# A change to a kernel

A Trainium2 kernel in raw Bass. Each change is traced through the code before it is run; then its result is given, and at the end why.

## The inputs

From the reference program:

~~~python
D_MODEL = 1024
BATCH = 1
SEQ = 512
DEPTH = 2
CHUNK = 64
EPS = 1e-6
HEAD_DIM = 64
A_HEADS = 8
A_KV_HEADS = 2
A_WINDOW = 128
A_WIN_CHUNKS = A_WINDOW // CHUNK
A_WIDTH = A_HEADS * HEAD_DIM
N_BUCKETS = 32
MAX_DISTANCE = 128
R_HEADS = 4
R_QK_DIM = 64
R_V_DIM = 128
R_WIDTH = R_HEADS * R_V_DIM
S_HEADS = 8
S_HEAD_DIM = 64
S_D_INNER = S_HEADS * S_HEAD_DIM
S_STATE = 64
S_GROUPS = 2
S_CONV = 4
S_XBC = S_D_INNER + 2 * S_GROUPS * S_STATE
D_MIX = A_WIDTH + R_WIDTH + S_D_INNER
IN_SPLITS = (A_HEADS * HEAD_DIM, A_KV_HEADS * HEAD_DIM, A_KV_HEADS * HEAD_DIM,
             R_HEADS * R_QK_DIM, R_HEADS * R_QK_DIM, R_WIDTH, R_WIDTH,
             S_D_INNER, S_XBC, S_HEADS)
D_IN = sum(IN_SPLITS)
FFN_DIM = 2816
FFN_CONV = 3
kernel_name = 'hybrid_swa_retention_ssd_convffn'
_drawn_inputs = setup_inputs
def setup_inputs(seed: int = 0) -> dict:
    key = jax.random.key(seed)
    ks = jax.random.split(key, 20)
    f32 = jnp.float32
    def nrm(k, shape, s):
        return jax.random.normal(k, shape, f32) * s
    x = nrm(ks[0], (BATCH, SEQ, D_MODEL), 1.0)
    w_in = nrm(ks[1], (DEPTH, D_MODEL, D_IN), D_MODEL ** -0.5)
    w_out = nrm(ks[2], (DEPTH, D_MIX, D_MODEL), D_MIX ** -0.5)
    norm_mix_g = 1.0 + nrm(ks[3], (DEPTH, D_MODEL), 0.02)
    norm_ffn_g = 1.0 + nrm(ks[4], (DEPTH, D_MODEL), 0.02)
    final_norm_g = 1.0 + nrm(ks[5], (D_MODEL,), 0.02)
    rel_bias = nrm(ks[6], (N_BUCKETS, A_HEADS), 0.5)
    attn_sinks = nrm(ks[7], (DEPTH, A_HEADS), 0.5)
    ret_gn_g = 1.0 + nrm(ks[8], (DEPTH, R_WIDTH), 0.02)
    ssm_conv_w = nrm(ks[9], (DEPTH, S_CONV, S_XBC), S_CONV ** -0.5)
    ssm_conv_b = nrm(ks[10], (DEPTH, S_XBC), 0.01)
    dt0 = jnp.exp(jax.random.uniform(ks[11], (DEPTH, S_HEADS), f32, math.log(1e-3), math.log(1e-1)))
    ssm_dt_bias = dt0 + jnp.log(-jnp.expm1(-dt0))
    ssm_A_log = jnp.log(jax.random.uniform(ks[12], (DEPTH, S_HEADS), f32, 1.0, 16.0))
    ssm_D = 1.0 + nrm(ks[13], (DEPTH, S_HEADS), 0.1)
    ssm_norm_g = 1.0 + nrm(ks[14], (DEPTH, S_D_INNER), 0.02)
    ffn_w_up = nrm(ks[15], (DEPTH, D_MODEL, 2 * FFN_DIM), D_MODEL ** -0.5)
    ffn_conv_w = nrm(ks[16], (DEPTH, FFN_CONV, FFN_DIM), FFN_CONV ** -0.5)
    ffn_conv_b = nrm(ks[17], (DEPTH, FFN_DIM), 0.01)
    ffn_w_down = nrm(ks[18], (DEPTH, FFN_DIM, D_MODEL), FFN_DIM ** -0.5)
    return {'x': x, 'w_in': w_in, 'w_out': w_out, 'norm_mix_g': norm_mix_g,
            'norm_ffn_g': norm_ffn_g, 'final_norm_g': final_norm_g, 'rel_bias': rel_bias,
            'attn_sinks': attn_sinks, 'ret_gn_g': ret_gn_g, 'ssm_conv_w': ssm_conv_w,
            'ssm_conv_b': ssm_conv_b, 'ssm_dt_bias': ssm_dt_bias, 'ssm_A_log': ssm_A_log,
            'ssm_D': ssm_D, 'ssm_norm_g': ssm_norm_g, 'ffn_w_up': ffn_w_up,
            'ffn_conv_w': ffn_conv_w, 'ffn_conv_b': ffn_conv_b, 'ffn_w_down': ffn_w_down}
def setup_inputs(seed=0):
    import zlib
    import numpy as np
    out = dict(_drawn_inputs(seed))
    spreads = {}
    factors = {'norm_ffn_g': 2.763,
     'final_norm_g': 19.777,
     'attn_sinks': 184.208,
     'ret_gn_g': 5.254,
     'ssm_conv_b': 5.392,
     'ssm_norm_g': 3.806,
     'ffn_conv_b': 8.0,
     'rel_bias': 2.868}
    for name, (base, spread) in spreads.items():
        noise = np.random.default_rng([zlib.crc32(name.encode()), seed]).standard_normal(out[name].shape)
        drawn = base * np.exp(spread * noise) if base else spread * noise
        out[name] = __import__('jax').numpy.asarray(drawn.astype(out[name].dtype))
    for name, factor in factors.items():
        out[name] = (out[name] * factor).astype(out[name].dtype)
    return out
~~~

## The kernel

This version passes the check below. Parts that the changes do not touch are left out, as marked.

~~~python
import math
import concourse.bass as bass
from concourse import mybir
from contextlib import ExitStack
DEPTH = 2
D, S, P = 1024, 512, 128
KD = D // P
FFN = 2816
FT = FFN // P
HALVES = ((0, 12), (12, 10))
BLK = 128
NB = S // BLK
CH = 64
NCH = S // CH
EPS = 1e-6
NEG = -1e30
TINY = 1e-30
SLOTS = 4
POOL_SQUARES = 2
FIRST_LOADS = "x0 w0 x1 x2 x3 w1 x4 x5 w2 x6 x7 w3".split()
U_CONV, U_K, U_V, U_Q, U_RK, U_RQ, U_RV = (0, 1, 2, 3, 5, 7), 4, 6, 8, 12, 14, 16
GROUP = 4
U_Z, U_RG = (20, 21, 22, 23), (24, 25, 26, 27)
N_IN = 28
U_OUT = N_IN
U_UP = [U_OUT + 24, 0]
U_DN = [U_UP[0] + 2 * HALVES[0][1], 0]
U_UP[1] = U_DN[0] + 8
U_DN[1] = U_UP[1] + 2 * HALVES[1][1]
N_UNITS = U_DN[1] + 8
N_EV = N_UNITS - 2
def unit_tiles():
    return [8] * N_IN + [4] * 24 + [8] * 24 + [12] * 8 + [8] * 20 + [10] * 8
# ... lines 34 to 43 left out
            at, k = at + m, k + m
            pack_end[(at - 1) // 4] = n
        units.append(runs)
        unit_end.append(n)
    return units, unit_end, [pack_end[i] for i in range(at // 4)], n
SEGS, UNIT_END, PACK_END, N_SEGS = segments()
N_PACKS = len(PACK_END)
SEG0 = 5
SCHEDULE = (
    "G0 G1 G2 G3 NORM U0 DT U1 U2 TK U3 TT D4 DTB D5 DTC D6 D7 CM D8 BC TOL D9 SA0 D10 D11 SB0 SA1 D12 D13 SB1 SA2 D14 D15 "
    "SB2 SA3 D16 D17 SB3 RV0 AS0 D18 RV1 AX0 D19 RV2 AT0 AS1 D20 RV3 AX1 AV0 D21 AT1 AS2 D22 AX2 AV1 "
    "SN0 D23 SX0 AT2 AS3 D24 AX3 AV2 SN1 D25 SX1 D26 AT3 RP0 D27 AV3 RP1 D28 RP2 D29 RP3 D30 RA0 D31 "
    "RB0 RA1 D32 RB1 RA2 D33 RB2 RA3 D34 RB3 D35 RN0 D36 D37 RX0 D38 RX1 D39 RN1 D40 D41 RX2 D42 RX3 "
    "D43 D44 D45 D46 D47 D48 D49 D50 D51"
).split()
def step_of(name):
    head = name.rstrip("0123456789")
    return head, int(name[len(head):]) if len(name) > len(head) else 0
BANKS = {
    "NORM": (5,), "DT": (5,), "TK": (4,), "CM": (4, 5), "BC": (0, 2, 3), "SA": (0,), "SB": (1, 4, 5),
    "AS": (0, 1, 4), "AT": (2, 3), "AV": (2,), "RP": (4,), "RV": (5,), "SN": (4,),
    "RA": (0, 1, 2), "RB": (3, 4, 5), "RN": (0, 1),
}
def bank_uses():
    count, number = [0] * 6, {}
    for name in SCHEDULE + ["FNORM"]:
        head, idx = step_of(name)
        banks = (5,) if name == "FNORM" else BANKS.get(head, ())
        for i, b in enumerate(banks):
            if idx == NB - 1 and (head, b) in (("SB", 1), ("RB", 5)):
                continue
            number[(name, i)] = count[b]
            count[b] += 1
    return number, count
BANK_USE, BANK_TOTAL = bank_uses()
ACT_LINKS = 5
DVE_LINKS = 82
KB = 256
OFF = {}
def lay(name, at, size):
    OFF[name] = (at, at + size)
    return at + size
# ... lines 86 to 104 left out
ARENA = _a
# ... lines 106 to 120 left out
def build(nc, a, out):
    f32, f32r = mybir.dt.float32, mybir.dt.float32r
    ALU, ACT, AX = mybir.AluOpType, mybir.ActivationFunctionType, mybir.AxisListType
    with ExitStack() as ctx:
        def sb(name, shape, dt=f32):
            return ctx.enter_context(nc.sbuf_tensor(name, shape, dt))
        def sem(name):
            return ctx.enter_context(nc.semaphore(name))
# ... lines 129 to 133 left out
        wdt_raw = sb("wdt_raw", [P, DEPTH * 64])
        wdt_g = sb("wdt_g", [P, KD, 32])
        arena = sb("arena", [P, ARENA])
        rstd, ssq = sb("rstd", [P, S]), sb("ssq", [P, S])
        sq = sb("sq", [P, 2, S])
# ... lines 139 to 142 left out
        consts, par = pieces(c_all, CONSTS), pieces(p_all, PARAMS)
        ident, ones, center, perm = (consts[n] for n in ("ident", "ones", "center", "perm"))
# ... lines 145 to 147 left out
        bias = sb("bias", [P, 4, P])
# ... lines 149 to 151 left out
        scratch = nc.dram_tensor("rel_scratch", (8, 64 * 192), f32, kind="Internal").ap()
        cum_rows = nc.dram_tensor("cum_rows", (8, S), f32, kind="Internal").ap()
        exp_rows = nc.dram_tensor("exp_rows", (8, S), f32, kind="Internal").ap()
        def ar(name, *dims):
            lo, hi = OFF[name]
            v = arena[:, lo:hi]
            if len(dims) == 1:
                return v.rearrange("p (a b) -> p a b", a=dims[0])
            if len(dims) == 2:
                return v.rearrange("p (a b c) -> p a b c", a=dims[0], b=dims[1])
            return v
# ... lines 163 to 183 left out
        dense = [ctx.enter_context(nc.psum_tensor(f"dense{i}", [P, 512], f32)) for i in range(2)]
        M = [ctx.enter_context(nc.psum_tensor(f"mix{i}", [P, 512], f32)) for i in range(6)]
        raw_loaded = [sem(f"raw_loaded{i}") for i in range(SLOTS)]
        hi_ready, lo_ready = sem("w_hi_ready"), sem("w_lo_ready")
        run_done = sem("run_done")
        evac, group_evac = sem("unit_evacuated"), sem("group_unit_evacuated")
        m_ready = [sem(f"mix{i}_ready") for i in range(6)]
        m_free = [sem(f"mix{i}_free") for i in range(6)]
        x_loaded, c_loaded = [sem(f"x_loaded{o}") for o in range(KD)], sem("consts_loaded")
        p_loaded, rel_loaded = sem("params_loaded"), sem("rel_loaded")
        rows_done, cum_written = sem("rows_done"), sem("cum_written")
        bc_loaded = [sem(f"bc_loaded{i}") for i in range(2)]
        ec_loaded = [sem(f"ec_loaded{i}") for i in range(2)]
        h_hi_ready, h_lo_ready = sem("h_hi_ready"), sem("h_lo_ready")
        sq_ready, ssq_added, rstd_ready = sem("sq_ready"), sem("ssq_added"), sem("rstd_ready")
        pool_sq_ready = sem("pool_sq_ready")
        dchain, achain = sem("vector_chain"), sem("scalar_chain")
        wdt_ready, dts_done, dt_in = sem("wdt_ready"), sem("dts_done"), sem("dt_in")
        conv_summed, conv_done = sem("conv_summed"), sem("conv_done")
        dt_exp, dt_one, dt_ln, dt_done = sem("dt_exp"), sem("dt_one"), sem("dt_ln"), sem("dt_done")
        wdec_in, wdec_exp, cdec_done = sem("wdec_in"), sem("wdec_exp"), sem("cdec_done")
        l_in, l_exp, lm_done = sem("l_in"), sem("l_exp"), sem("lm_done")
        cbm_done = sem("cbm_done")
        cs_done, h_done = sem("cs_done"), sem("h_state_done")
        z_silu, yg_done, z_sq, z_sum = sem("z_silu"), sem("yg_done"), sem("z_sq"), sem("z_summed")
        grs, gn_done, s_hi, s_lo = sem("group_rs"), sem("group_normed"), sem("ssd_hi"), sem("ssd_lo")
        lg_in, lg_exp, p_done = sem("lg_in"), sem("lg_exp"), sem("p_done")
# ... lines 211 to 221 left out
        def bank(b, parts):
            return M[b][:, :].rearrange("p (a c) -> p a c", a=parts)
        def ready(name, i, l):
            return l * BANK_TOTAL[BANKS_OF(name)[i]] + BANK_USE[(name, i)] + 1
        @block.sync
        def _(sp):
            sp.dma_start(p_all[:, :], a["params"]).then_inc(p_loaded, 16)
            sp.dma_start(ar("relh")[0:32, :], a["rel"]).then_inc(rel_loaded, 16)
            for name in FIRST_LOADS:
                i = int(name[1:])
                if name[0] == "x":
                    sp.dma_start(x[:, i, :], a["xT"][i]).then_inc(x_loaded[i], 16)
                else:
                    sp.dma_start(w_raw[:, i, :], a["w"][i]).then_inc(raw_loaded[i], 16)
            sp.dma_start(wdt_raw[:, :], a["wdt"]).then_inc(c_loaded, 16)
            sp.dma_start(c_all[:, :], a["consts"]).then_inc(c_loaded, 16)
            def spread_bias():
                sp.wait_ge(relt_ready, 1)
                sp.dma_start(scratch.rearrange("h (q r) -> h q r", r=192)[:, :, 0:191],
                             relt.unsqueeze(1).broadcast_to([8, CH, 191])).then_inc(rel_written, 16)
            def biases():
                sp.wait_ge(rel_written, 16)
                for h in range(8):
                    t, hh = h // 2, h % 2
                    shear = scratch[h:h + 1, 63:63 + CH * 191].rearrange("o (q r) -> (o q) r", r=191)
                    sp.dma_start(bias[64 * hh:64 * hh + 64, t, :], shear[:, 0:P]).then_inc(bias_loaded, 16)
            for l in range(DEPTH):
                def weights(g0, g1):
                    with sp.Fori(g0, g1) as i:
                        for s in range(SLOTS):
                            sp.wait_ge(lo_ready, i * SLOTS + (l * N_PACKS + SLOTS + s + 1))
                            sp.dma_start(w_raw[:, s, :], a["w"][i * SLOTS + (l * N_PACKS + SLOTS + s)])\
                                .then_inc(raw_loaded[s], 16)
                def spread(n):
                    c = slice(BLK * n, BLK * n + BLK)
                    sp.dma_start(lms[:, n % 2].rearrange("p g j s -> p (g j) s"),
                                 cum_rows[:, c].unsqueeze(0).broadcast_to([P, 8, BLK])).then_inc(bc_loaded[n % 2], 16)
                    if n:
                        for g in range(2):
                            sp.dma_start(css[64 * g:64 * g + 64, n % 2],
                                         exp_rows[4 * g:4 * g + 4, c].unsqueeze(0).broadcast_to([64, 4, BLK]))\
                                .then_inc(ec_loaded[n % 2], 16)
# ... lines 264 to 269 left out
                weights(2, 5)
                sp.wait_ge(rows_done, l + 1)
                sp.wait_ge(m_free[5], ready("CM", 1, l) + 1)
                for i, rows in enumerate((cum_rows, exp_rows)):
                    for b in range(NB):
                        sp.dma_start(rows[:, BLK * b:BLK * b + BLK], crows[32 * b:32 * b + 8, i, :])\
                            .then_inc(cum_written, 16)
                sp.wait_ge(cum_written, (l + 1) * (16 * 2 * NB))
                spread(0)
                spread(1)
                weights(5, 7)
                sp.wait_ge(m_ready[4], ready("SB0", 1, l))
                sp.wait_ge(m_ready[5], ready("SB0", 2, l))
                spread(2)
                weights(7, 8)
                sp.wait_ge(m_ready[4], ready("SB1", 1, l))
                sp.wait_ge(m_ready[5], ready("SB1", 2, l))
                spread(3)
                weights(8, N_PACKS // SLOTS)
            for o in range(KD):
                sp.wait_ge(y_ready, o + 1)
                sp.dma_start(out[o], yt[:, o, :]).then_inc(stored, 16)
            sp.wait_ge(stored, 16 * KD)
        @block.gpsimd
        def _(pool):
            nc.gpsimd.memset(tok[:, :], 0.0).then_inc(lo_ready, SLOTS)
            def low(s, pack):
                pool.wait_ge(hi_ready, pack + 1)
                nc.gpsimd.tensor_tensor(w_lo[:, s, :], w_raw[:, s, :], w_hi[:, s, :].bitcast(f32),
                                        ALU.subtract).then_inc(lo_ready, 1)
            for o in range(POOL_SQUARES):
                pool.wait_ge(x_loaded[o], 16)
                nc.gpsimd.tensor_tensor(ssq[:, :] if o == 0 else sq[:, o % 2, :], x[:, o, :], x[:, o, :],
                                        ALU.mult).then_inc(pool_sq_ready, 1)
                low(o, o)
            for s in range(POOL_SQUARES, SLOTS):
                low(s, s)
            def lows(l, g0, g1):
                with pool.Fori(g0, g1) as i:
                    for s in range(SLOTS):
                        low(s, l * N_PACKS + s + i * SLOTS)
            with pool.Fori(0, DEPTH) as l:
                at = 1
                for n in range(2):
                    g = (SEGS[U_Z[2 * n + 1] + 2][-1][0] + 1) // SLOTS
                    lows(l, at, g)
                    at = g
                    pool.wait_ge(z_sq, l * 4 + 2 * n + 2)
                    nc.gpsimd.tensor_tensor(sq[:, 0, :], sq[:, 0, :], sq[:, 1, :], ALU.add).then_inc(z_sum, 1)
                lows(l, at, N_PACKS // SLOTS)
                with pool.If(l < DEPTH - 1):
                    for s in range(SLOTS):
                        low(s, l * N_PACKS + (N_PACKS + s))
        @block.scalar
        def _(act):
            links = [0]
            base = [0]
            def link(ins):
                links[0] += 1
                ins.then_inc(achain, 1)
                act.wait_ge(achain, base[0] + links[0])
            def high_tile(e, o):
                nc.scalar.activation(h_hi[:, o, :], x[:, o, :], ACT.Copy,
                                     scale=gcol(e, o)).then_inc(h_hi_ready, 1)
            def square_tile(e, o):
                if o >= 3:
                    act.wait_ge(ssq_added, e * 7 + o - 2)
                dst = ssq[:, :] if o == 0 else sq[:, o % 2, :]
                nc.scalar.activation(dst, x[:, o, :], ACT.Square).then_inc(sq_ready, 1)
            def norm_tile(e, o, l_evac):
                act.wait_ge(evac, l_evac)
                high_tile(e, o)
                square_tile(e, o)
            def rms(e, name, l):
                act.wait_ge(m_ready[5], ready(name, 0, l))
                nc.scalar.activation(rstd[:, :], M[5][:, :], ACT.Ln, scale=1.0 / D,
                                     bias=par["eps"][:, 0:1]).then_inc(m_free[5], 1)
                act.wait_ge(m_free[5], ready(name, 0, l) + 1)
                nc.scalar.activation(rstd[:, :], rstd[:, :], ACT.Exp, scale=-0.5).then_inc(rstd_ready, 1)
            def gcol(e, o):
                return par["g"][:, bass.ds(e * KD + o, 1)]
            nc.scalar.preload_act_table(ACT.Exp)
            act.wait_ge(p_loaded, 16)
            def first_square(o):
                if o >= KD - 2:
                    act.wait_ge(ssq_added, 1)
                dst = sq[:, o % 2, :] if o >= KD - 2 else sq0[:, o, :]
                nc.scalar.activation(dst, x[:, o, :], ACT.Square).then_inc(sq_ready, 1)
            for name in FIRST_LOADS:
# ... lines 359 to 365 left out
                if i >= POOL_SQUARES and name[0] == "x":
                    first_square(i)
            act.wait_ge(c_loaded, 16 * N_CONST_LOADS)
            with act.Fori(0, DEPTH) as l:
                base[0] = l * ACT_LINKS
                links[0] = 0
                packs = [SLOTS]
                def hi_pack(slot, group, free):
                    act.wait_ge(raw_loaded[slot], (l * (N_PACKS // SLOTS) + group + 1) * 16)
                    act.wait_ge(run_done, l * N_SEGS + (SEG0 + free))
                    nc.scalar.activation(w_hi[:, slot, :], w_raw[:, slot, :], ACT.Copy).then_inc(hi_ready, 1)
                def hi_to(last):
                    while packs[0] <= last:
                        p = packs[0]
                        hi_pack(p % SLOTS, p // SLOTS, PACK_END[p - SLOTS])
                        packs[0] += 1
                def conv_silu(n):
                    t = U_CONV.index(n)
                    dst = bcT[:, t, :] if t < 2 else xs[:, t - 2, :]
                    act.wait_ge(conv_summed, l * 6 + t + 1)
                    nc.scalar.activation(dst, dst, ACT.Silu).then_inc(conv_done, 1)
                def split_from(dst, src, done):
                    nc.scalar.activation(dst, src, ACT.Copy).then_inc(done, 1)
# ... lines 389 to 543 left out
        def _(dve):
            V = nc.vector
            links = [0]
            base = [0]
            def link(ins):
                links[0] += 1
                ins.then_inc(dchain, 1)
                dve.wait_ge(dchain, base[0] + links[0])
            def gcol(e, o):
                return par["g"][:, bass.ds(e * KD + o, 1)]
            for i in range(6):
                V.memset(rstd[:, i:i + 1], 0.0).then_inc(m_free[i], 1)
            V.memset(rstd[:, 6:7], 0.0).then_inc(evac, 2)
            V.memset(rstd[:, 7:8], 0.0).then_inc(sq_ready, POOL_SQUARES)
            for i in range(2):
                link(V.memset(pad[:, i, 0:3], 0.0))
            link(V.memset(wdt_g[:, :, :], 0.0))
            dve.wait_ge(relt_mm, 1)
            V.tensor_copy(relt, dense[0][0:8, 0:191]).then_inc(relt_ready, 1)
            dve.wait_ge(p_loaded, 16)
            def low_tile(e, o):
                dve.wait_ge(h_hi_ready, e * 8 + o + 1)
                V.scalar_tensor_tensor(h_lo[:, o, :], x[:, o, :], gcol(e, o), h_hi[:, o, :].bitcast(f32),
                                       ALU.mult, ALU.subtract).then_inc(h_lo_ready, 1)
            def sum_tile(e, o):
                dve.wait_ge(sq_ready, e * 8 + o + 1)
                if o > 1:
                    dve.wait_ge(ssq_added, e * 7 + o - 1)
                V.tensor_tensor(ssq[:, :], ssq[:, :], sq[:, o % 2, :], ALU.add).then_inc(ssq_added, 1)
            def norm_tile(e, o):
                low_tile(e, o)
                if o:
                    sum_tile(e, o)
            def first_sum(o):
                if o < POOL_SQUARES:
                    dve.wait_ge(pool_sq_ready, o + 1)
                dve.wait_ge(sq_ready, o + 1)
                if o > 1:
                    dve.wait_ge(ssq_added, o - 1)
                src = sq[:, o % 2, :] if o < POOL_SQUARES else sq0[:, o, :]
                V.tensor_tensor(ssq[:, :], ssq[:, :], src, ALU.add).then_inc(ssq_added, 1)
            for o in range(KD):
                low_tile(0, o)
                if o > 2:
                    first_sum(o - 2)
            dve.wait_ge(c_loaded, 16 * N_CONST_LOADS)
            with dve.Fori(0, DEPTH) as l:
                base[0] = l * DVE_LINKS
                links[0] = 3
                for o in (KD - 2, KD - 1):
                    sum_tile(l * 2, o)
                def lo_from(dst, src, hi, done):
                    V.tensor_tensor(dst, src, hi.bitcast(f32), ALU.subtract).then_inc(done, 1)
                def conv(n):
                    t = U_CONV.index(n)
                    dst = bcT[:, t, :] if t < 2 else xs[:, t - 2, :]
                    taps = par["sconv"]
                    link(V.tensor_scalar(dst, pad[:, n % 2, 3:3 + S], taps[:, bass.ds(l * 30 + t * 5 + 3, 1)],
                                         taps[:, bass.ds(l * 30 + t * 5 + 4, 1)], ALU.mult, ALU.add))
                    for k in (2, 1, 0):
                        ins = V.scalar_tensor_tensor(
                            dst, pad[:, n % 2, k:k + S], taps[:, bass.ds(l * 30 + t * 5 + k, 1)],
                            dst, ALU.mult, ALU.add)
                        if k:
                            link(ins)
                    ins.then_inc(conv_summed, 1)
                V.memset(ak[:, 0:CH], 0.0)
                V.memset(av[:, 0:CH], 0.0)
                V.tensor_tensor(wdt_g[:, :, 0:8],
                                wdt_raw[:, bass.ds(l * 64, 64)].rearrange("p (k h) -> p k h", h=8),
                                par["g"][:, bass.ds(l * 2 * KD, KD)].unsqueeze(2).broadcast_to([P, KD, 8]),
                                ALU.mult).then_inc(wdt_ready, 1)
                for name in SCHEDULE:
                    step, n = step_of(name)
                    if step == "U":
                        if n == 0:
                            dve.wait_ge(rstd_ready, l * 2 + 1)
                        dve.wait_ge(run_done, l * N_SEGS + (SEG0 + UNIT_END[n]))
                        row = pad[:, n % 2, 3:3 + S]
                        if n < 2:
                            V.tensor_tensor(row, dense[n][:, :], rstd[:, :], ALU.mult).then_inc(evac, 1)
                            dve.wait_ge(evac, l * N_EV + n + 3)
                        else:
                            V.tensor_tensor(row, M[n][:, :], rstd[:, :], ALU.mult).then_inc(group_evac, 1)
                            dve.wait_ge(group_evac, l * 2 + n - 1)
                        conv(n)
                    elif step == "D":
                        dve.wait_ge(run_done, l * N_SEGS + (SEG0 + UNIT_END[n]))
                        d = dense[n % 2]
                        row = pad[:, n % 2, 3:3 + S]
# ... lines 634 to 658 left out
                        else:
                            V.tensor_tensor(dst, d[:, :], rstd[:, :], ALU.mult).then_inc(evac, 1)
                        if n in U_CONV:
                            dve.wait_ge(evac, l * N_EV + n + 1)
                            conv(n)
                        elif n in U_Z:
                            t = U_Z.index(n)
                            dve.wait_ge(z_silu, l * 4 + t + 1)
                            dve.wait_ge(y_sum, l * 8 + 8)
                            V.tensor_tensor(xs[:, t, :], xs[:, t, :], row, ALU.mult).then_inc(yg_done, 1)
                    elif step == "DT":
                        dve.wait_ge(m_ready[5], ready(name, 0, l))
                        V.tensor_tensor(dts, M[5][:, :], rstd[:, :], ALU.mult).then_inc(m_free[5], 1)
                    elif step == "TK":
                        dve.wait_ge(m_ready[4], ready(name, 0, l))
                        V.tensor_tensor(dt_v[:, :].rearrange("p (b h) -> p b h", h=8),
                                        M[4][:, 0:32].rearrange("p (b h) -> p b h", h=8),
                                        par["dtb"][:, bass.ds(l * 8, 8)].unsqueeze(1).broadcast_to([P, NB, 8]),
                                        ALU.add).then_inc(m_free[4], 1)
                        dve.wait_ge(m_free[4], ready(name, 0, l) + 1)
                        V.tensor_scalar(dt_a[:, :], dt_v[:, :], 0.0, None, ALU.max).then_inc(dt_in, 1)
                    elif step == "DTB":
                        dve.wait_ge(dt_exp, l + 1)
# ... lines 682 to 700 left out
                    elif step == "TOL":
                        dve.wait_ge(wdec_exp, l + 1)
                        link(V.tensor_tensor(wdec[:, :], wdec[:, :], tok[:, 0:32], ALU.mult))
                        for g in range(2):
                            dve.wait_ge(m_ready[2 + g], ready("BC", 1 + g, l))
                            V.tensor_tensor(cbm[:, g], bank(2 + g, NB), consts["causal"][:, :].unsqueeze(1)
                                            .broadcast_to([P, NB, P]), ALU.mult).then_inc(m_free[2 + g], 1)
                    elif step == "SA":
                        def heads(t, at):
                            return t[:, at:at + 8].unsqueeze(2).broadcast_to([P, 8, 64])
# ... lines 711 to 860 left out
                for half, (g0, ng) in enumerate(HALVES):
                    k0 = links[0]
                    e0 = UNIT_END[U_UP[half] - 1]
                    with dve.Fori(0, ng) as i:
                        fi = l * FT + g0 + i
                        if half == 0:
                            dve.wait_ge(rstd_ready, l * 2 + 2)
                        dve.wait_ge(run_done, l * N_SEGS + (SEG0 + e0 + 2) + i * 4)
                        V.tensor_tensor(fpad[:, 2:2 + S], dense[0][:, :], rstd[:, :], ALU.mult).then_inc(evac, 1)
                        dve.wait_ge(evac, l * N_EV + (U_UP[half] + 1) + i * 2)
                        dve.wait_ge(f_scaled, fi + 1)
# ... lines 872 to 875 left out
                        V.scalar_tensor_tensor(fy, fpad[:, 0:S], par["fconv"][:, bass.ds(fi * 4, 1)],
                                               fy, ALU.mult, ALU.add).then_inc(f_conv, 1)
                        dve.wait_ge(run_done, l * N_SEGS + (SEG0 + e0 + 4) + i * 4)
                        V.tensor_tensor(fb, dense[1][:, :], rstd[:, :], ALU.mult).then_inc(evac, 1)
                        dve.wait_ge(evac, l * N_EV + (U_UP[half] + 2) + i * 2)
                        dve.wait_ge(f_silu, fi + 1)
# ... lines 882 to 884 left out
                        V.tensor_tensor(m_lo[:, bass.ds(i, 1), :], fg.unsqueeze(1),
                                        m_hi[:, bass.ds(i, 1), :].bitcast(f32), ALU.subtract).then_inc(f_lo, 1)
                    links[0] = k0 + ng
                    for n in range(U_DN[half], U_DN[half] + 8):
                        o = n - U_DN[half]
                        dve.wait_ge(run_done, l * N_SEGS + (SEG0 + UNIT_END[n]))
                        V.tensor_tensor(x[:, o, :], dense[n % 2][:, :], x[:, o, :], ALU.add).then_inc(evac, 1)
                        if half == 1 and o:
                            low_tile(l * 2 + 2, o - 1)
                        if half == 1 and 1 < o < KD - 1:
                            sum_tile(l * 2 + 2, o - 1)
                with dve.If(l < DEPTH - 1):
                    low_tile(l * 2 + 2, KD - 1)
                assert links[0] == 3 + DVE_LINKS, links
            dve.wait_ge(rstd_ready, 2 * DEPTH + 1)
            for o in range(KD):
                V.scalar_tensor_tensor(yt[:, o, :], x[:, o, :], par["g"][:, 2 * DEPTH * KD + o:2 * DEPTH * KD + o + 1],
                                       rstd[:, :], ALU.mult, ALU.mult).then_inc(y_ready, 1)
        @block.tensor
        def _(pe):
            T = nc.tensor
            def mm(dst, lhsT, rhs, start=True, stop=True):
                return T.matmul(dst, lhsT, rhs, start=start, stop=stop)
            pe.wait_ge(rel_loaded, 16)
            mm(dense[0][0:8, 0:191], relw, relh).then_inc(relt_mm, 1)
            mm(dense[1][0:8, 0:8], relw, relw).then_inc(run_done, SEG0)
            pe.wait_ge(relt_ready, 1)
            def unit(bankno, number, runs, src_hi, src_lo, wait_for_tile=None):
# ... lines 913 to 915 left out
                for slot, pack, t0, k0, m in runs:
                    pe.wait_ge(hi_ready, pack + 1)
                    for j in range(m):
# ... lines 919 to 923 left out
                        mm(d, w, src_lo(k), start=False, stop=False)
                    pe.wait_ge(lo_ready, pack + 1 + SLOTS)
                    for j in range(m):
                        k = k0 + j
                        ins = mm(d, w_lo[:, slot, P * (t0 + j):P * (t0 + j) + P], src_hi(k),
                                 start=False, stop=k == last)
                    ins.then_inc(run_done, 1)
            def h_tile(event):
                def wait(k):
                    pe.wait_ge(h_hi_ready, event * 8 + k + 1)
                    pe.wait_ge(h_lo_ready, event * 8 + k + 1)
                return wait
            h_src = (lambda k: h_hi[:, k, :], lambda k: h_lo[:, k, :])
            def m_src(t0):
                return (lambda k: m_hi[:, t0 + k, :], lambda k: m_lo[:, t0 + k, :])
            def norm(e, name, l):
                pe.wait_ge(c_loaded, 16 * N_CONST_LOADS)
                pe.wait_ge(ssq_added, e * 7 + 7)
                take(name, 0, l)
                mm(M[5][:, :], ones[:, :], ssq[:, :]).then_inc(m_ready[5], 1)
            def take(name, i, l):
                pe.wait_ge(m_free[BANKS_OF(name)[i]], ready(name, i, l))
            with pe.Fori(0, DEPTH) as l:
                def dense_unit(n, src, wait_for_tile=None):
                    runs = [(p % SLOTS, l * N_PACKS + p, t0, k0, m) for p, t0, k0, m in SEGS[n]]
                    unit(n % 2, l * N_EV + n - 2, runs, *src, wait_for_tile)
                group_banks = (dense[0], dense[1], M[2], M[3])
                def group_mm(u, k, low, start=False, stop=False):
                    w = (w_lo if low else w_hi)[:, k % SLOTS, P * u:P * u + P]
                    d = group_banks[u][:, :]
                    ins = mm(d, w, h_hi[:, k, :], start, stop)
                    return ins if low else mm(d, w, h_lo[:, k, :], False, False)
                def group_pack(k):
                    h_tile(l * 2)(k)
                    pe.wait_ge(hi_ready, l * N_PACKS + k + 1)
                    for u in range(GROUP):
                        if k == 0 and u < 2:
                            pe.wait_ge(evac, l * N_EV + u + 1)
                        elif k == 0:
                            pe.wait_ge(m_free[u], l * BANK_TOTAL[u] + 1)
                        group_mm(u, k, False, start=k == 0)
                    pe.wait_ge(lo_ready, l * N_PACKS + k + 1 + SLOTS)
                    for u in range(GROUP):
                        ins = group_mm(u, k, True)
                    ins.then_inc(run_done, 1)
                def group_unit(u):
                    for k in range(SLOTS, KD):
                        h_tile(l * 2)(k)
                        pe.wait_ge(hi_ready, l * N_PACKS + k + 1)
                        group_mm(u, k, False)
                        if u == GROUP - 1:
                            group_mm(u, k, True, stop=k == KD - 1).then_inc(run_done, 1)
                    if u < GROUP - 1:
                        for k in range(SLOTS, KD):
                            pe.wait_ge(lo_ready, l * N_PACKS + k + 1 + SLOTS)
                            ins = group_mm(u, k, True, stop=k == KD - 1)
                        ins.then_inc(run_done, 1)
                def ret_tile(k):
                    pe.wait_ge(r_lo, l * 4 + k + 1)
                for name in SCHEDULE:
                    step, n = step_of(name)
                    blk = slice(BLK * n, BLK * n + BLK)
                    if step == "G":
                        group_pack(n)
                    elif step == "U":
                        group_unit(n)
                    elif step == "D":
                        if n < N_IN:
                            dense_unit(n, h_src)
                        else:
                            part = (n - N_IN) // 8
                            if n == N_IN:
                                pe.wait_ge(s_lo, l * 4 + 4)
                            elif n == N_IN + 8:
                                pe.wait_ge(m_free[2], ready("AV3", 0, l) + 1)
# ... lines 999 to 1001 left out
                    elif step == "DT":
                        pe.wait_ge(wdt_ready, l + 1)
                        take(name, 0, l)
                        for r in range(2):
# ... lines 1006 to 1009 left out
                    elif step == "TT":
                        pe.wait_ge(m_free[5], ready("DT", 0, l) + 1)
                        take("TK", 0, l)
                        for b in range(NB):
                            ins = mm(M[4][:, 8 * b:8 * b + 8], dts[:, BLK * b:BLK * b + BLK], consts["sel"][:, :])
                        ins.then_inc(m_ready[4], 1)
                    elif step == "CM":
                        pe.wait_ge(dt_done, l + 1)
                        take(name, 0, l)
                        mm(M[4][:, 0:32], consts["causal"][:, :], dt_a[:, :])
                        mm(M[4][:, 32:64], ones[:, :], dt_a[:, :]).then_inc(m_ready[4], 1)
                        take(name, 1, l)
                        for b in range(NB):
# ... lines 1023 to 1172 left out
                    elif step == "RN":
                        for j in range(2):
                            pe.wait_ge(r_sq, l * 4 + 2 * n + j + 1)
                            take(name, j, l)
                            mm(M[j][:, :], ones[:, :], sq[:, j, :]).then_inc(m_ready[j], 1)
                for half, (g0, ng) in enumerate(HALVES):
                    p0 = SEGS[U_UP[half]][0][0]
                    def up(u, i):
                        runs = [(2 * u + s, l * N_PACKS + (p0 + 2 * u + s) + i * 4, 0, 4 * s, 4) for s in range(2)]
                        unit(u, l * N_EV + (U_UP[half] - 2 + u) + i * 2, runs, *h_src,
                             h_tile(l * 2 + 1) if half == 0 and u == 0 else None)
                    def g_tile(k):
                        if k in (0, ng - 1):
                            pe.wait_ge(f_lo, l * FT + (g0 + ng - 1 + (k > 0)))
# ... lines 1187 to 1190 left out
                                norm(l * 2 + 1, "FNORM", l)
                            up(1, i)
                        else:
                            up(0, i)
                            up(1, i)
                    for n in range(U_DN[half], U_DN[half] + 8):
                        dense_unit(n, m_src(0), g_tile if n == U_DN[half] else None)
            take("NORM", 0, DEPTH)
            pe.wait_ge(ssq_added, DEPTH * 14 + KD - 3)
            mm(M[5][:, :], ones[:, :], ssq[:, :], True, False)
            for o in (KD - 2, KD - 1):
                pe.wait_ge(sq_ready, DEPTH * 16 + o + 1)
                ins = mm(M[5][:, :], ones[:, :], sq[:, o % 2, :], False, o == KD - 1)
            ins.then_inc(m_ready[5], 1)
CONSTS = {"ident": P, "ones": P, "center": P, "perm": P, "sel": 8, "causal": P, "cos": S, "sin": S,
          "decin": 4 * P, "qdec": 2 * P, "kdec": 4, "gch": 2}
PARAMS = {"g": (2 * DEPTH + 1) * KD, "sconv": DEPTH * 30, "sng": DEPTH * 4, "gng": DEPTH * 4,
          "fconv": DEPTH * FT * 4, "D": DEPTH * 4, "sinks": DEPTH * 4, "dtb": DEPTH * 8, "alog": DEPTH * 8, "eps": 1}
N_CONST_LOADS = 2
def pieces(tile, widths):
    at, views = 0, {}
    for n, w in widths.items():
        views[n] = tile[:, at:at + w]
        at += w
    return views
def BANKS_OF(name):
    if name == "FNORM":
        return BANKS["NORM"]
    head, _ = step_of(name)
    return BANKS[head]
def constants():
# ... lines 1222 to 1235 left out
    c["cos"] = np.tile(np.cos(ang.astype(np.float64)), (4, 1)).astype(f)
    c["sin"] = np.tile(np.sin(ang.astype(np.float64)), (4, 1)).astype(f)
    lgam = np.log(1.0 - 2.0 ** (-5.0 - np.arange(4)))
    diff = i[None, :] - i[:, None]
    scale = 64 ** -0.5
# ... lines 1241 to 1270 left out
    def unit(w, out_cols):
        tiles.extend(w[P * k:P * k + P][:, out_cols] for k in range(w.shape[0] // P))
# ... lines 1273 to 1287 left out
    tiles.extend(np.zeros((P, P), np.float32) for _ in range(4 * SLOTS))
    t = np.stack(tiles).reshape(-1, 4, P, P)
    return np.ascontiguousarray(t.transpose(0, 2, 1, 3)).reshape(-1, P, 512)
def lay_out(i):
    import numpy as np
    def arr(n):
        return np.asarray(i[n])
    def by_feature(v):
        return np.ascontiguousarray(v.reshape(v.shape[0], -1, P).transpose(2, 0, 1)).reshape(P, -1)
# ... lines 1297 to 1301 left out
    wdt = arr("w_in")[:, :, -8:].reshape(DEPTH, KD, P, 8)
# ... lines 1303 to 1315 left out
    for n, v in (("dtb", "ssm_dt_bias"), ("alog", "ssm_A_log")):
        p[n] = np.tile(arr(v).reshape(1, -1), (P, 1))
# ... lines 1318 to 1320 left out
def kernel(**inputs):
# ... lines 1322 to 1327 left out
    a = {n: nc.dram_tensor("in_" + n, v.shape, f32, kind="ExternalInput").ap() for n, v in arrays.items()}
    out = nc.dram_tensor("out_y", (KD, P, S), f32, kind="ExternalOutput").ap()
# ... lines 1330 to 1334 left out
~~~

## The check

Each version is built for the chip and then run in the instruction-level simulator with its race detector on. The run must end, and the outputs must be finite and agree with the reference within bounds. A version can fail by a data race, a semaphore race, a deadlock, NaN or inf, wrong values, a read of memory that it has not written, or a refusal by the build. The simulator fills memory that was never written with NaN and refuses most reads of bytes that still belong to an earlier tile.

## Change 1, to the kernel above

~~~diff
--- before.py
+++ after.py
@@ -50,7 +50,7 @@
 N_PACKS = len(PACK_END)
 SEG0 = 5
 SCHEDULE = (
-    "G0 G1 G2 G3 NORM U0 DT U1 U2 TK U3 TT D4 DTB D5 DTC D6 D7 CM D8 BC TOL D9 SA0 D10 D11 SB0 SA1 D12 D13 SB1 SA2 D14 D15 "
+    "G0 G1 G2 G3 H0 H1 NORM DT L0 U0 DX L1 U1 L2 U2 L3 TT D4 TK U3 DTB D5 DTC D6 D7 CM D8 BC TOL D9 SA0 D10 D11 SB0 SA1 D12 D13 SB1 SA2 D14 D15 "
     "SB2 SA3 D16 D17 SB3 RV0 AS0 D18 RV1 AX0 D19 RV2 AT0 AS1 D20 RV3 AX1 AV0 D21 AT1 AS2 D22 AX2 AV1 "
     "SN0 D23 SX0 AT2 AS3 D24 AX3 AV2 SN1 D25 SX1 D26 AT3 RP0 D27 AV3 RP1 D28 RP2 D29 RP3 D30 RA0 D31 "
     "RB0 RA1 D32 RB1 RA2 D33 RB2 RA3 D34 RB3 D35 RN0 D36 D37 RX0 D38 RX1 D39 RN1 D40 D41 RX2 D42 RX3 "
@@ -60,7 +60,7 @@
     head = name.rstrip("0123456789")
     return head, int(name[len(head):]) if len(name) > len(head) else 0
 BANKS = {
-    "NORM": (5,), "DT": (5,), "TK": (4,), "CM": (4, 5), "BC": (0, 2, 3), "SA": (0,), "SB": (1, 4, 5),
+    "NORM": (1,), "DT": (5,), "TK": (4,), "CM": (4, 5), "BC": (0, 2, 3), "SA": (0,), "SB": (1, 4, 5),
     "AS": (0, 1, 4), "AT": (2, 3), "AV": (2,), "RP": (4,), "RV": (5,), "SN": (4,),
     "RA": (0, 1, 2), "RB": (3, 4, 5), "RN": (0, 1),
 }
@@ -198,7 +198,7 @@
         sq_ready, ssq_added, rstd_ready = sem("sq_ready"), sem("ssq_added"), sem("rstd_ready")
         pool_sq_ready = sem("pool_sq_ready")
         dchain, achain = sem("vector_chain"), sem("scalar_chain")
-        wdt_ready, dts_done, dt_in = sem("wdt_ready"), sem("dts_done"), sem("dt_in")
+        wdt_loaded, wdt_zero, wdt_ready, dt_in = sem("wdt_loaded"), sem("wdt_zero"), sem("wdt_ready"), sem("dt_in")
         conv_summed, conv_done = sem("conv_summed"), sem("conv_done")
         dt_exp, dt_one, dt_ln, dt_done = sem("dt_exp"), sem("dt_one"), sem("dt_ln"), sem("dt_done")
         wdec_in, wdec_exp, cdec_done = sem("wdec_in"), sem("wdec_exp"), sem("cdec_done")
@@ -233,7 +233,7 @@
                     sp.dma_start(x[:, i, :], a["xT"][i]).then_inc(x_loaded[i], 16)
                 else:
                     sp.dma_start(w_raw[:, i, :], a["w"][i]).then_inc(raw_loaded[i], 16)
-            sp.dma_start(wdt_raw[:, :], a["wdt"]).then_inc(c_loaded, 16)
+            sp.dma_start(wdt_raw[:, :], a["wdt"]).then_inc(wdt_loaded, 16)
             sp.dma_start(c_all[:, :], a["consts"]).then_inc(c_loaded, 16)
             def spread_bias():
                 sp.wait_ge(relt_ready, 1)
@@ -308,7 +308,15 @@
                 with pool.Fori(g0, g1) as i:
                     for s in range(SLOTS):
                         low(s, l * N_PACKS + s + i * SLOTS)
+            nc.gpsimd.memset(wdt_g[:, :, :], 0.0).then_inc(wdt_zero, 1)
+            pool.wait_ge(p_loaded, 16)
+            pool.wait_ge(wdt_loaded, 16)
+            pool.wait_ge(wdt_zero, 1)
             with pool.Fori(0, DEPTH) as l:
+                nc.gpsimd.tensor_tensor(wdt_g[:, :, 0:8],
+                                        wdt_raw[:, bass.ds(l * 64, 64)].rearrange("p (k h) -> p k h", h=8),
+                                        par["g"][:, bass.ds(l * 2 * KD, KD)].unsqueeze(2).broadcast_to([P, KD, 8]),
+                                        ALU.mult).then_inc(wdt_ready, 1)
                 at = 1
                 for n in range(2):
                     g = (SEGS[U_Z[2 * n + 1] + 2][-1][0] + 1) // SLOTS
@@ -341,10 +349,10 @@
                 high_tile(e, o)
                 square_tile(e, o)
             def rms(e, name, l):
-                act.wait_ge(m_ready[5], ready(name, 0, l))
-                nc.scalar.activation(rstd[:, :], M[5][:, :], ACT.Ln, scale=1.0 / D,
-                                     bias=par["eps"][:, 0:1]).then_inc(m_free[5], 1)
-                act.wait_ge(m_free[5], ready(name, 0, l) + 1)
+                act.wait_ge(m_ready[1], ready(name, 0, l))
+                nc.scalar.activation(rstd[:, :], M[1][:, :], ACT.Ln, scale=1.0 / D,
+                                     bias=par["eps"][:, 0:1]).then_inc(m_free[1], 1)
+                act.wait_ge(m_free[1], ready(name, 0, l) + 1)
                 nc.scalar.activation(rstd[:, :], rstd[:, :], ACT.Exp, scale=-0.5).then_inc(rstd_ready, 1)
             def gcol(e, o):
                 return par["g"][:, bass.ds(e * KD + o, 1)]
@@ -557,7 +565,6 @@
             V.memset(rstd[:, 7:8], 0.0).then_inc(sq_ready, POOL_SQUARES)
             for i in range(2):
                 link(V.memset(pad[:, i, 0:3], 0.0))
-            link(V.memset(wdt_g[:, :, :], 0.0))
             dve.wait_ge(relt_mm, 1)
             V.tensor_copy(relt, dense[0][0:8, 0:191]).then_inc(relt_ready, 1)
             dve.wait_ge(p_loaded, 16)
@@ -589,7 +596,7 @@
             dve.wait_ge(c_loaded, 16 * N_CONST_LOADS)
             with dve.Fori(0, DEPTH) as l:
                 base[0] = l * DVE_LINKS
-                links[0] = 3
+                links[0] = 2
                 for o in (KD - 2, KD - 1):
                     sum_tile(l * 2, o)
                 def lo_from(dst, src, hi, done):
@@ -609,10 +616,6 @@
                     ins.then_inc(conv_summed, 1)
                 V.memset(ak[:, 0:CH], 0.0)
                 V.memset(av[:, 0:CH], 0.0)
-                V.tensor_tensor(wdt_g[:, :, 0:8],
-                                wdt_raw[:, bass.ds(l * 64, 64)].rearrange("p (k h) -> p k h", h=8),
-                                par["g"][:, bass.ds(l * 2 * KD, KD)].unsqueeze(2).broadcast_to([P, KD, 8]),
-                                ALU.mult).then_inc(wdt_ready, 1)
                 for name in SCHEDULE:
                     step, n = step_of(name)
                     if step == "U":
@@ -666,8 +669,8 @@
                             dve.wait_ge(z_silu, l * 4 + t + 1)
                             dve.wait_ge(y_sum, l * 8 + 8)
                             V.tensor_tensor(xs[:, t, :], xs[:, t, :], row, ALU.mult).then_inc(yg_done, 1)
-                    elif step == "DT":
-                        dve.wait_ge(m_ready[5], ready(name, 0, l))
+                    elif step == "DX":
+                        dve.wait_ge(m_ready[5], ready("DT", 0, l))
                         V.tensor_tensor(dts, M[5][:, :], rstd[:, :], ALU.mult).then_inc(m_free[5], 1)
                     elif step == "TK":
                         dve.wait_ge(m_ready[4], ready(name, 0, l))
@@ -895,7 +898,7 @@
                             sum_tile(l * 2 + 2, o - 1)
                 with dve.If(l < DEPTH - 1):
                     low_tile(l * 2 + 2, KD - 1)
-                assert links[0] == 3 + DVE_LINKS, links
+                assert links[0] == 2 + DVE_LINKS, links
             dve.wait_ge(rstd_ready, 2 * DEPTH + 1)
             for o in range(KD):
                 V.scalar_tensor_tensor(yt[:, o, :], x[:, o, :], par["g"][:, 2 * DEPTH * KD + o:2 * DEPTH * KD + o + 1],
@@ -940,7 +943,7 @@
                 pe.wait_ge(c_loaded, 16 * N_CONST_LOADS)
                 pe.wait_ge(ssq_added, e * 7 + 7)
                 take(name, 0, l)
-                mm(M[5][:, :], ones[:, :], ssq[:, :]).then_inc(m_ready[5], 1)
+                mm(M[1][:, :], ones[:, :], ssq[:, :]).then_inc(m_ready[1], 1)
             def take(name, i, l):
                 pe.wait_ge(m_free[BANKS_OF(name)[i]], ready(name, i, l))
             with pe.Fori(0, DEPTH) as l:
@@ -966,18 +969,20 @@
                     for u in range(GROUP):
                         ins = group_mm(u, k, True)
                     ins.then_inc(run_done, 1)
-                def group_unit(u):
+                def group_high(u):
                     for k in range(SLOTS, KD):
                         h_tile(l * 2)(k)
                         pe.wait_ge(hi_ready, l * N_PACKS + k + 1)
                         group_mm(u, k, False)
-                        if u == GROUP - 1:
-                            group_mm(u, k, True, stop=k == KD - 1).then_inc(run_done, 1)
-                    if u < GROUP - 1:
-                        for k in range(SLOTS, KD):
-                            pe.wait_ge(lo_ready, l * N_PACKS + k + 1 + SLOTS)
-                            ins = group_mm(u, k, True, stop=k == KD - 1)
-                        ins.then_inc(run_done, 1)
+                def group_low(u):
+                    for k in range(SLOTS, KD):
+                        pe.wait_ge(lo_ready, l * N_PACKS + k + 1 + SLOTS)
+                        ins = group_mm(u, k, True, stop=k == KD - 1)
+                    ins.then_inc(run_done, 1)
+                def group_last(u):
+                    for k in range(SLOTS, KD):
+                        group_mm(u, k, False)
+                        group_mm(u, k, True, stop=k == KD - 1).then_inc(run_done, 1)
                 def ret_tile(k):
                     pe.wait_ge(r_lo, l * 4 + k + 1)
                 for name in SCHEDULE:
@@ -985,8 +990,15 @@
                     blk = slice(BLK * n, BLK * n + BLK)
                     if step == "G":
                         group_pack(n)
-                    elif step == "U":
-                        group_unit(n)
+                    elif step == "H":
+                        group_high(n)
+                    elif step == "L":
+                        if n == GROUP - 1:
+                            group_last(n)
+                        else:
+                            if n == GROUP - 2:
+                                group_high(n)
+                            group_low(n)
                     elif step == "D":
                         if n < N_IN:
                             dense_unit(n, h_src)
@@ -1197,16 +1209,16 @@
                         dense_unit(n, m_src(0), g_tile if n == U_DN[half] else None)
             take("NORM", 0, DEPTH)
             pe.wait_ge(ssq_added, DEPTH * 14 + KD - 3)
-            mm(M[5][:, :], ones[:, :], ssq[:, :], True, False)
+            mm(M[1][:, :], ones[:, :], ssq[:, :], True, False)
             for o in (KD - 2, KD - 1):
                 pe.wait_ge(sq_ready, DEPTH * 16 + o + 1)
-                ins = mm(M[5][:, :], ones[:, :], sq[:, o % 2, :], False, o == KD - 1)
-            ins.then_inc(m_ready[5], 1)
+                ins = mm(M[1][:, :], ones[:, :], sq[:, o % 2, :], False, o == KD - 1)
+            ins.then_inc(m_ready[1], 1)
 CONSTS = {"ident": P, "ones": P, "center": P, "perm": P, "sel": 8, "causal": P, "cos": S, "sin": S,
           "decin": 4 * P, "qdec": 2 * P, "kdec": 4, "gch": 2}
 PARAMS = {"g": (2 * DEPTH + 1) * KD, "sconv": DEPTH * 30, "sng": DEPTH * 4, "gng": DEPTH * 4,
           "fconv": DEPTH * FT * 4, "D": DEPTH * 4, "sinks": DEPTH * 4, "dtb": DEPTH * 8, "alog": DEPTH * 8, "eps": 1}
-N_CONST_LOADS = 2
+N_CONST_LOADS = 1
 def pieces(tile, widths):
     at, views = 0, {}
     for n, w in widths.items():
~~~

### Trace

1. The hunks, in order.
- `SCHEDULE`: G0..G3 are followed by H0 H1 NORM DT L0 U0 DX L1 U1 L2 U2 L3 TT D4 TK U3. H and L are tensor steps, U and DX are vector steps.
- `BANKS`: NORM moves from (5,) to (1,).
- Semaphores: `dts_done` goes, `wdt_loaded` and `wdt_zero` appear.
- Sync: the `wdt_raw` load signals `wdt_loaded`.
- Pool: it zeroes `wdt_g` and writes the product into it at the head of each layer.
- Scalar `rms`: bank 5 becomes bank 1, in data and in semaphores.
- Vector: the `wdt_g` memset and product go, `links[0]` starts at 2, and DT becomes DX.
- Tensor `norm` and the final sum write `M[1]`; `group_unit` splits into high, low and last.
- `N_CONST_LOADS` becomes 1.

2. Does every step have a known bank number? H, L and DX have no `BANKS` entry, so `BANKS.get(head, ())` gives none. DX asks for `ready("DT", 0, l)`, which exists. The first-layer values for bank 5 are: DT number 0, take at 1, `m_ready[5]` at 1, and TT waits for `ready("DT", 0, l) + 1` = 2. The vector memset supplies 1 and DX's release supplies 2, so these agree.

3. The split group. `G0..G3` open dense0, dense1, `M[2]`, `M[3]` for k 0..3. H0, H1 add the high parts of k 4..7 to units 0 and 1. L0 and L1 add the low parts; L2 runs `group_high(2)` and then `group_low(2)`; L3 runs `group_last(3)`. Each unit gets high and low once, with stop at k=7. L3 has no waits of its own: `hi_ready` up to k=7 and `h_tile` were met in H0, and `lo_ready` up to k=7 in L0, on the same tensor stream. `run_done` rises by 1, 1, 1, 4, as before, so the `UNIT_END` counts survive.

4. Does NORM on `M[1]` hit an open group? `group_banks` is `(dense[0], dense[1], M[2], M[3])`. The name index `u` is 1 for dense1, but `M[1]` is a separate tensor. The `start` of NORM clears only `M[1]`'s bits; the Trainium skill's PSUM page limits the clear to the output's bank. It closes.

5. DX needs `rstd`. The vector stream reaches DX after U0, and U0 waits `rstd_ready >= l * 2 + 1`. U0's other wait is L0's `run_done`; L0 comes after DT on the tensor stream, and DT waits for `wdt_ready` and `m_free[5] >= 1`, neither of which depends on U0 in layer 0. No cycle there.

6. Who writes `wdt_g` before DT reads? Pool memset, `pool.wait_ge(wdt_zero, 1)`, then the product after `p_loaded` and `wdt_loaded`, both 16. The operands are SBUF, legal for GpSimd. In layer 1, can Pool overwrite while DT of layer 0 reads? Pool first performs lows for later packs; these wait `hi_ready`, whose producer waits `run_done` from units after DT. The matmuls complete in program order, so DT's reads are over. This closes.

7. Counts of loads and links. Consts alone now signals `c_loaded`, giving 16 = 16 * 1. The vector chain has two pad links before the loop, matching `links[0] = 2` and the end assert `2 + DVE_LINKS`. The remaining uses of `base[0]` stay consistent.

8. Bank numbering for FNORM. `bank_uses` is outside the hunks and still says `banks = (5,) if name == "FNORM"`. `BANKS_OF("FNORM")` returns `BANKS["NORM"]`, now (1,). Do the two tallies agree? Bank 1 is counted for NORM (1), SB0..SB2 (3, SB3 being skipped), AS (4), RA (4) and RN (2): 14. Bank 5 is counted for DT, CM, SB (4), RV (4), RB0..RB2 (3): 13, then FNORM takes number 13 and the total becomes 14. The physical uses are 15 on bank 1 and 13 on bank 5.

9. Layer 0, FNORM on the tensor side. `ready("FNORM", 0, 0)` = 0 * 14 + 13 + 1 = 14. `m_free[1]` holds 1 from the memset plus 14 releases, so all earlier users are finished only at 15. `take` passes at 14, one release short of the last RN user of `M[1]`. Later data dependencies may still cover that particular reader.

10. The scalar side of FNORM. `rms` waits `m_ready[1] >= 14`. The matmul groups NORM, SB, AS, RA, RN have already raised it to 14, while the FNORM matmul raises it to 15. So `rms` does not wait for `mm(M[1][:, :], ones[:, :], ssq[:, :])`. The scalar call site is left out, but `rms` is the shared routine for these norms. That matmul waits `ssq_added >= 14`, needing the last square and the vector addition after it. The scalar engine can go straight from its square to Ln. Nothing orders the Ln read of `M[1]` against the tensor write. The PSUM page of the Trainium skill says that two engines in one bank and quadrant at once collide, and that such accesses must be guarded by semaphore.

11. Inside `rms`, the second wait is `m_free[1] >= 15`. RN1's release already makes 15; Ln's own is 16. The Exp that reads `rstd` is therefore not held for Ln's completion either, a second unordered pair on `rstd`.

12. Layer 1, if reached. NORM waits `m_ready[1] >= 15`, already met by layer 0's FNORM, so the same read-before-write recurs. On bank 5, DT takes at 1 * 14 + 0 + 1 = 15, but `m_free[5]` holds 1 + 13 = 14, and only DX behind DT can raise it. The tensor stream would stop there for ever.

13. Weighing. The bank 5 shortfall is a certain hang, but in layer 1. The missing order on `M[1]` arises earlier, at layer 0's FNORM, where both norm waits are satisfied by earlier uses. The race detector should meet the scalar read of `M[1]` against the tensor write, or Ln against Exp on `rstd`, before the tensor engine reaches layer 1's DT. The forecast is a data race, with the hang as the next candidate.

Verdict before the run: it fails with a data race (chance of passing: 2 in 100).

### Result

The version failed with a data race.

~~~text
RaceCondition: Single-core race (core 0)
READ(rstd) without proper synchronization with prior op WRITE(rstd) which is Activation instruction #217, but this READ is only synchronized with Activation instructions through #210.
Prior Instruction I-1681 : ACT Activation wait:S[mix1_ready]>=R[Activation_tmp_1439] out=[dt.float32@rstd_set:[[512, 128], [1, 512]]] in=[dt.float32@mix1_set:[[512, 128], [1, 512]], dt.float32@params_set+340:[[341, 128], [1, 1]], 0.0009765625, 0] func=ActivationFunctionType.Ln  update:S[mix1_free]++1
Current Instruction I-1683 : ACT Activation wait:S[mix1_free]>=R[Activation_tmp_1481] out=[dt.float32@rstd_set:[[512, 128], [1, 512]]] in=[dt.float32@rstd_set:[[512, 128], [1, 512]], 0, -0.5, 0] func=ActivationFunctionType.Exp  update:S[rstd_ready]++1
~~~

## Trying a fix

Step 11 found this pair, from step 8's wrong tally: I-1681 is the Ln, I-1683 the Exp; `mix1_free` is `m_free[1]`, and the Exp is synchronized through #210, short of #217. The repair counts FNORM on NORM's bank, curing steps 9, 10 and 12 too.

~~~diff
--- before.py
+++ after.py
@@ -69,5 +69,5 @@
     for name in SCHEDULE + ["FNORM"]:
         head, idx = step_of(name)
-        banks = (5,) if name == "FNORM" else BANKS.get(head, ())
+        banks = BANKS.get("NORM" if name == "FNORM" else head, ())
         for i, b in enumerate(banks):
             if idx == NB - 1 and (head, b) in (("SB", 1), ("RB", 5)):
~~~

Bank 1 now counts 15 uses and bank 5 counts 13. FNORM takes at 15, Ln waits for 15 and Exp for 16; layer 1's NORM takes at 16 and its DT at 14, the counts the releases supply. The final NORM takes at 31, which 1 + 30 reaches. No space is added. The remaining risk is a fault in layer 1 or in a left-out scalar step that the first run did not reach; a pass is likely. Chance of passing: 88 in 100.

The patched version passed the check.

The run confirms that with FNORM counted on NORM's bank the whole check passes, both layers included; the patched version was not run on a chip. The patch cures the fault and adds no order beyond the intended count. It gives up no part of the change. An `FNORM` entry in `BANKS` that agrees with `NORM` would serve too, with the special case in `bank_uses` dropped.

## Why change 1 failed

The rule that decides the case: a wait for at least N orders a reader after its producer only if N cannot be reached without the producer's own increment or one ordered after it. `ready` takes its total from `BANKS_OF` and its use number from `bank_uses`, so both must name one bank. In the kernel before the change both literals said bank 5, and the counts agreed.

A chip would be harmed too: `m_ready[1]` reaches 14 before the FNORM matmul, so Ln may read bank 1 before the sum is there, and layer 1's DT waits for a count never reached.

The trace in hindsight. Steps 8 to 11 decided it and hold; step 11 names the very pair in the message. The result leaves unshown the tensor pair on `M[1]` of step 10, since the message names only `rstd`, and the hang of step 12, which was not run. The recount removes the grounds for both in the patched version. Step 3's `UNIT_END` claim rested on the left-out `segments`, and step 10 on the left-out scalar call site of `rms`.

To carry over. When a step moves to another PSUM bank, check every place that names its bank, the use counter's special cases included, and recount both banks' waits at a late use and in the second layer.
